# A change to a kernel

A Trainium2 kernel in Tile. Each change is traced through the code before it is run; then its result is given, and at the end why.

## The inputs

From the reference program:

~~~python
D_MODEL = 1024
BATCH = 1
SEQ = 1024
DEPTH = 2
MEM_LEN = 256
N_EVEN = (DEPTH + 1) // 2
N_ODD = DEPTH // 2
EPS = 1e-6
A_HEADS = 4
A_WIDTH = D_MODEL // 2
HEAD_DIM = A_WIDTH // A_HEADS
IDX_HEADS = 16
IDX_DIM = 64
TOPK_MAX = 256
Q_BLOCK = 128
ROPE_THETA = 500000.0
POOL_WINDOWS = (2, 4, 8, 16)
B_WIDTH = D_MODEL - A_WIDTH
POOL_GROUP = B_WIDTH // len(POOL_WINDOWS)
AB_SIZES = (A_WIDTH, A_WIDTH, A_WIDTH, B_WIDTH, IDX_HEADS * IDX_DIM, IDX_HEADS, IDX_DIM)
IN_AB = sum(AB_SIZES)
AB_SPLITS = [int(s) for s in np.cumsum(AB_SIZES)[:-1]]
D_CONV = D_MODEL
CONV_WIDTH = 31
C_HEADS = 4
C_HEAD_DIM = D_MODEL // C_HEADS
D_FF = -(-8 * D_MODEL // (3 * 256)) * 256
kernel_name = 'hybrid_dsa_pool_conformer_trunk'
_drawn_inputs = setup_inputs
def setup_inputs(seed: int = 0) -> dict:
    key = jax.random.key(seed)
    ks = iter(jax.random.split(key, 40))
    def dense(shape, fan_in):
        return jax.random.normal(next(ks), shape, jnp.float32) * fan_in ** -0.5
    def gain(shape):
        return 1.0 + 0.05 * jax.random.normal(next(ks), shape, jnp.float32)
    def bias(shape):
        return 0.02 * jax.random.normal(next(ks), shape, jnp.float32)
    return {
        'x': jax.random.normal(next(ks), (BATCH, SEQ, D_MODEL), jnp.float32),
        'mem': jax.random.normal(next(ks), (BATCH, MEM_LEN, D_MODEL), jnp.float32),
        'norm_mix': gain((DEPTH, D_MODEL)),
        'norm_cross': gain((DEPTH, D_MODEL)),
        'norm_mem': gain((DEPTH, D_MODEL)),
        'norm_ffn': gain((DEPTH, D_MODEL)),
        'w_in_ab': dense((N_EVEN, D_MODEL, IN_AB), D_MODEL),
        'a_q_norm': gain((N_EVEN, HEAD_DIM)),
        'a_k_norm': gain((N_EVEN, HEAD_DIM)),
        'pool_w': dense((N_EVEN, len(POOL_WINDOWS), POOL_GROUP, POOL_GROUP), POOL_GROUP),
        'pool_scale': gain((N_EVEN, B_WIDTH)),
        'w_out_ab': dense((N_EVEN, D_MODEL, D_MODEL), D_MODEL),
        'conv_w_in': dense((N_ODD, D_MODEL, 2 * D_CONV), D_MODEL),
        'conv_b_in': bias((N_ODD, 2 * D_CONV)),
        'conv_dw_w': dense((N_ODD, CONV_WIDTH, D_CONV), CONV_WIDTH),
        'conv_dw_b': bias((N_ODD, D_CONV)),
        'conv_ln_g': gain((N_ODD, D_CONV)),
        'conv_ln_b': bias((N_ODD, D_CONV)),
        'conv_w_out': dense((N_ODD, D_CONV, D_MODEL), D_CONV),
        'cross_wq': dense((DEPTH, D_MODEL, D_MODEL), D_MODEL),
        'cross_wk': dense((DEPTH, D_MODEL, D_MODEL), D_MODEL),
        'cross_wv': dense((DEPTH, D_MODEL, D_MODEL), D_MODEL),
        'cross_q_norm': gain((DEPTH, C_HEAD_DIM)),
        'cross_k_norm': gain((DEPTH, C_HEAD_DIM)),
        'cross_wo': dense((DEPTH, D_MODEL, D_MODEL), D_MODEL),
        'ffn_w_gate': dense((DEPTH, D_MODEL, D_FF), D_MODEL),
        'ffn_w_up': dense((DEPTH, D_MODEL, D_FF), D_MODEL),
        'ffn_w_down': dense((DEPTH, D_FF, D_MODEL), D_FF),
    }
def setup_inputs(seed=0):
    import zlib
    import numpy as np
    out = dict(_drawn_inputs(seed))
    spreads = {}
    factors = {'norm_cross': 8.0,
     'norm_mem': 5.986,
     'a_q_norm': 8.0,
     'a_k_norm': 8.0,
     'conv_b_in': 5.572,
     'conv_dw_b': 3.254,
     'conv_ln_b': 6.386,
     'cross_q_norm': 8.0,
     'cross_k_norm': 8.0}
    for name, (base, spread) in spreads.items():
        noise = np.random.default_rng([zlib.crc32(name.encode()), seed]).standard_normal(out[name].shape)
        drawn = base * np.exp(spread * noise) if base else spread * noise
        out[name] = __import__('jax').numpy.asarray(drawn.astype(out[name].dtype))
    for name, factor in factors.items():
        out[name] = (out[name] * factor).astype(out[name].dtype)
    return out
~~~

## The kernel

This version passes the check below. Parts that the changes do not touch are left out, as marked.

~~~python
import math
from contextlib import ExitStack, contextmanager
import numpy as np
import concourse.bass as bass
import concourse.tile as tile
from concourse import mybir
from concourse.masks import make_identity
from concourse._compat import with_exitstack
F32 = mybir.dt.float32
F32R = mybir.dt.float32r
U32 = mybir.dt.uint32
I32 = mybir.dt.int32
AF = mybir.ActivationFunctionType
ALU = mybir.AluOpType
AX = mybir.AxisListType
P = 128
T = 1024
D = 1024
NK = D // P
HALF = 512
EPS = 1e-6
TOPK = 256
FILL = -3.4028234663852886e38
NEG = -1.0e37
NF = 22
MEM = 256
TAPS = 31
WINDOWS = (2, 4, 8, 16)
V_MIX, V_CROSS, V_MEM, V_FFN = 0, 16, 32, 48
V_AQ, V_AK, V_PS = 64, 65, 66
V_CB, V_DW, V_DB, V_LG, V_LB = 70, 86, 86 + 248, 342, 350
V_CQ, V_CK = 358, 362
NV = 366
@with_exitstack
def trunk_kernel(ctx: ExitStack, tc: tile.TileContext, io, dbg=None):
    nc = tc.nc
    uid = [0]
    def nm(s):
        uid[0] += 1
        return f"{s}_{uid[0]}"
    def pool(stack, name, **kw):
        return stack.enter_context(tc.tile_pool(name=name, bufs=1, reuse_waits="tile", **kw))
    PSUM = bass.MemoryType.PSUM
    cpool = ctx.enter_context(tc.tile_pool(name="const", bufs=1))
    com = pool(ctx, "common")
    dpool = ctx.enter_context(tc.tile_pool(name="spill", bufs=1, space=bass.MemoryType.DRAM))
    ps = pool(ctx, "ps", space=PSUM)
    def A(shape=(P, 1024), dt=F32, name="a"):
        return com.tile(list(shape), dt, tag="A", bufs=24, name=nm(name))
    def H(tag, shape=(P, 512), dt=F32):
        return com.tile(list(shape), dt, tag=tag, bufs={"sq": 3, "acc": 2, "xt": 3}[tag], name=nm(tag))
    def tiny(n=4, dt=F32, name="t"):
        return cpool.tile([P, 8], dt, tag="tiny", bufs=32, name=nm(name))[:, :n]
    def G(shape=(P, 512), name="g"):
        return ps.tile(list(shape), F32, tag="G", bufs=3, name=nm(name))
    def B(shape=(P, 512), name="b"):
        return ps.tile(list(shape), F32, tag="B", bufs=1, name=nm(name))
    def tap(name, ap):
        if dbg is not None and name in dbg:
            nc.sync.dma_start(dbg[name], ap)
    vecs = cpool.tile([P, NV], F32, name="vecs")
    nc.sync.dma_start(vecs, io["vecs"])
    ident = cpool.tile([P, P], F32, name="ident")
    make_identity(nc, ident)
    ones = cpool.tile([P, 1], F32, name="ones")
    nc.vector.memset(ones, 1.0)
    neghalf = cpool.tile([P, 8], F32, name="neghalf")
    nc.vector.memset(neghalf, -0.5)
    def vcol(c):
        return vecs[:, c:c + 1]
    def hs(half):
        return slice(half * HALF, (half + 1) * HALF)
    def tk(t):
        return slice(t * P, (t + 1) * P)
    def split(hi, lo, src, lo_eng=None):
        nc.scalar.activation(hi, src, AF.Copy)
        (lo_eng or nc.vector).tensor_tensor(lo, src, hi.bitcast(F32), op=ALU.subtract)
    class Stream:
        def __init__(self, alloc, ahead):
            self.src, self.alloc, self.ahead, self.made, self.at = [], alloc, ahead, [], 0
        def add(self, src, shape=(NK, P), eng=None):
            self.src.append((src, shape, eng))
        def _make(self):
            src, shape, eng = self.src[len(self.made)]
            n = shape[0] * shape[1]
            raw = com.tile([P] + list(shape), F32, tag="raw", bufs=2, name=nm("raw"))
            nc.sync.dma_start(raw, src)
            w = self.alloc(n)
            hi, lo = (w[:, i].rearrange("p (a b) -> p a b", b=shape[1]) for i in range(2))
            split(hi, lo, raw, eng)
            self.made.append((hi, lo))
        def prefetch(self, n):
            while len(self.made) < min(len(self.src), self.at + n):
                self._make()
        def next(self):
            self.prefetch(1 + self.ahead)
            w = self.made[self.at]
            self.made[self.at] = None
            self.at += 1
            return w
    W = Stream(lambda n: com.tile([P, 2, n], F32R, tag="w", bufs=4, name=nm("w")), 2)
    PL = nc.gpsimd
    def add_kv(l, eng):
        for m in range(NK):
            W.add(io["wk"][l, m], eng=eng)
        for n in range(2):
            for kp in range(4):
                W.add(io["wv"][l, n, kp], (2, HALF), eng)
    add_kv(0, PL)
    W.add(io["w_ikw"], (NK, 80), PL)
    for m in range(8):
        W.add(io["w0"][m], eng=PL)
    for m in (19, 18, 17, 16, 8, 9, 10, 11, 12, 13, 14, 15):
        W.add(io["w0"][m], eng=PL)
    for kp in range(4):
        W.add(io["w0v"][kp], (2, HALF), PL)
    add_kv(1, None)
    def add_ffn(l, chunks):
        for f in chunks:
            W.add(io["w_gate"][l, f])
            W.add(io["w_up"][l, f])
    def add_each(w):
        for m in range(w.shape[0]):
            W.add(w[m])
    def add_cross(l):
        for w in ("wq", "wq", "wo", "wo"):
            add_each(io[w][l])
    TAIL = [(f, f + 1) for f in range(18, NF, 2)]
    add_each(io["w_out"])
    add_cross(0)
    add_ffn(0, range(NF))
    add_ffn(0, TAIL[0])
    add_each(io["conv_in"][:12])
    add_ffn(0, range(TAIL[1][0], NF))
    add_each(io["conv_in"][12:])
    add_each(io["conv_in"][:12])
    add_each(io["conv_out"])
    add_each(io["conv_in"][12:])
    add_each(io["wq"][1])
    add_each(io["conv_out"])
    for w in ("wq", "wo", "wo"):
        add_each(io[w][1])
    add_ffn(1, range(NF))
    def mm3(out, lhs, rhs, first, last):
        (lh, ll), (rh, rl) = lhs, rhs
        nc.tensor.matmul(out, lh, rh, start=first, stop=False)
        nc.tensor.matmul(out, lh, rl, start=False, stop=False)
        nc.tensor.matmul(out, ll, rh, start=False, stop=last)
    def gemm_tile(out, w, xs, half, order=range(NK), cut=slice(None)):
        hi, lo = w
        for n, k in enumerate(order):
            xh, xl = xs(k, half)
            mm3(out, (hi[:, k], lo[:, k]), (xh[:, cut], xl[:, cut]), n == 0, n == NK - 1)
    def rstd_of(ss, n, inv, post=None):
        ms, rs = tiny(n, name="ms"), tiny(n, name="rs")
        nc.vector.tensor_scalar(ms, ss, inv, EPS, op0=ALU.mult, op1=ALU.add)
        nc.gpsimd.tensor_tensor(rs, ms, neghalf[:, :n], op=ALU.pow)
        if post is not None:
            nc.vector.tensor_scalar_mul(rs, rs, post)
        return rs
    def token_sums(out, src, n):
        for t in range(n // P):
            nc.tensor.matmul(out[:, t:t + 1], src[:, tk(t)], ones, start=True, stop=True)
    def broadcast(out, rs, cols):
        for i, c in enumerate(cols):
            nc.tensor.matmul(out[:, tk(i)], rs[:, c:c + 1].to_broadcast([P, P]), ident, start=True, stop=True)
    def sum_squares(src, n):
        acc = H("acc")
        for k in range(NK):
            d = acc if k == 0 else H("sq")
            nc.scalar.activation(d[:, :n], src(k), AF.Square)
            if k:
                nc.vector.tensor_tensor(acc[:, :n], acc[:, :n], d[:, :n], op=ALU.add)
        return acc
    def rms(src, n, gcol, dst):
        acc = sum_squares(src, n)
        nt = n // P
        st = B(name="st")
        token_sums(st, acc, n)
        rs = rstd_of(st[:, :nt], nt, 1.0 / D)
        bc = B(name="bc")
        broadcast(bc, rs, range(nt))
        for k in range(NK):
            t = H("xt")
            nc.vector.scalar_tensor_tensor(t[:, :n], src(k), vcol(gcol + k), bc[:, :n], op0=ALU.mult, op1=ALU.mult)
            hi, lo = dst(k)
            split(hi, lo, t[:, :n])
    def pairs(name):
        made = {}
        def get(k, half):
            if (k, half) not in made:
                made[k, half] = A((P, 2, HALF), F32R, name)
            t = made[k, half]
            return t[:, 0], t[:, 1]
        return get
    def normer(h, gcol, name):
        xn = pairs(name)
        return xn, lambda half: rms(lambda k: h(k, half), HALF, gcol, lambda k: xn(k, half))
    def ordered(tile_of, after=None):
        ws = {}
        for lo in (0, 4):
            for half in range(2):
                for m in range(lo, lo + 4):
                    if m not in ws:
                        ws[m] = W.next()
                    tile_of(m, half, ws[m])
                    if half:
                        del ws[m]
                if lo and after:
                    after(half)
    def load_mem(new):
        mem = [new((P, 4, MEM), F32, "mem") for _ in range(2)]
        for i in range(2):
            nc.sync.dma_start(mem[i], io["memT"][:, 4 * i:4 * i + 4])
        return mem
    def norm_mem(l, mem, new):
        mh = [new((P, 4, MEM), F32R, "mh") for _ in range(2)]
        ml = [new((P, 4, MEM), F32R, "ml") for _ in range(2)]
        rms(lambda k: mem[k // 4][:, k % 4], MEM, V_MEM + 8 * l,
            lambda k: (mh[k // 4][:, k % 4], ml[k // 4][:, k % 4]))
        return mh, ml
# ... lines 222 to 247 left out
    def cross_v(l, mhl, v):
        mh, ml = mhl
        for n in range(2):
            ws = [W.next() for _ in range(4)]
            for t in range(2):
                p = G(name="pv")
                for k in range(NK):
                    w = ws[k // 2]
                    mm3(p, (mh[k // 4][:, k % 4, tk(t)], ml[k // 4][:, k % 4, tk(t)]),
                        (w[0][:, k % 2], w[1][:, k % 2]), k == 0, k == NK - 1)
                nc.scalar.activation(v[t][:, hs(n)], p, AF.Copy)
                yield
    kvd = [[dpool.tile([P, T], F32, name=f"kvd{l}{i}") for i in range(4)] for l in range(2)]
    def kv_spilled(l, mhl, new=A, stat=G):
        kT = [new((P, 4, MEM), F32, "kT") for _ in range(2)]
        yield from cross_k(l, mhl, kT, stat)
        for i in range(2):
            nc.sync.dma_start(kvd[l][i], kT[i].rearrange("p a b -> p (a b)"))
        v = [new((P, T), F32, "cv") for _ in range(2)]
        yield from cross_v(l, mhl, v)
        for i in range(2):
            nc.sync.dma_start(kvd[l][2 + i], v[i])
    def kv_load(l, right):
        kvp = pool(right, f"kv{l}", side="right")
        kv = [kvp.tile([P, T], F32, name=nm("kv")) for i in range(4)]
        for i in range(4):
            nc.sync.dma_start(kv[i], kvd[l][i])
        return [t.rearrange("p (a b) -> p a b", b=MEM) for t in kv[:2]], kv[2:]
    def mixer0(right):
        st = ExitStack()
        psx = pool(st, "psx0", space=PSUM)
        def X(name="px"):
            return psx.tile([P, 1024], F32, tag="X", bufs=2, name=nm(name))
        p0 = ExitStack()
        mp = pool(p0, "mem0")
        def M(shape, dt, name):
            return mp.tile(list(shape), dt, name=nm(name))
# ... lines 285 to 287 left out
        for half in range(2):
            for k in range(NK):
                nc.sync.dma_start(xt[k][:, hs(half)], io["xT"][:, k, hs(half)])
        xn, norm = normer(lambda k, half: xt[k][:, hs(half)], V_MIX, "xn")
        mhl = norm_mem(0, mem, M)
        norm(0)
        for i, _ in enumerate(kv_spilled(0, mhl, M, B)):
            if i == 7:
                norm(1)
        p0.close()
        scp = pool(st, "scores")
        p1 = ExitStack()
        ikp = pool(p1, "indexer")
        ciq, siq = (ikp.tile([P, T], F32, name=n) for n in ("ciq", "siq"))
        ikh, ikl = (ikp.tile([P, T], F32R, name=n) for n in ("ikh", "ikl"))
# ... lines 303 to 306 left out
        for half in range(2):
# ... lines 308 to 312 left out
        def iq_gemm(m):
            w = W.next()
            pa, pb = G(name="pia"), G(name="pib")
            gemm_tile(pa[:, :256], w, xn, 0, cut=slice(256, 512))
            gemm_tile(pb, w, xn, 1)
            iq = A((P, T - TOPK), name="iq")
            nc.scalar.activation(iq[:, :256], pa[:, :256], AF.Copy)
            nc.scalar.activation(iq[:, 256:], pb, AF.Copy)
            return iq
        iqs = iq_gemm(0)
        iw = cpool.tile([P, 8, 16], F32, name="iw")
# ... lines 324 to 337 left out
        QI = T - TOPK
        lo64, hi64 = slice(0, 64), slice(64, 128)
        sc = {i: scp.tile([P, (i + 1) * P], F32, name=f"sc{i}") for i in range(2, 8)}
        for m in range(8):
# ... lines 342 to 347 left out
            stk = [A((P, QI), F32R, "stk") for _ in range(2)]
            for j, (own, other) in enumerate(((lo64, hi64), (hi64, lo64))):
                nc.scalar.activation(stk[j][own], iq[own], AF.Copy)
                nc.vector.tensor_tensor(stk[j][other], iq[own], stk[j][own].bitcast(F32), op=ALU.subtract)
            if m < 7:
                iqs = iq_gemm(m + 1)
            for i in range(2, 8):
                nk = (i + 1) * P
                for j, own in enumerate((lo64, hi64)):
                    q0 = i * P - TOPK
                    p = X("psc")
                    for c in range(0, nk, 512):
                        n = min(512, nk - c)
                        nc.tensor.matmul(p[:, c:c + n], stk[j][:, q0:q0 + P], ikh[:, c:c + n], start=True, stop=False)
                        last = nc.tensor.matmul(p[:, c:c + n], stk[j][own, q0:q0 + P], ikl[own, c:c + n], start=False, stop=True)
                    r = ikp.tile([P, nk], F32, tag="r", bufs=3, name=nm("r"))
                    nc.scalar.activation(r, p[:, :nk], AF.Relu)
# ... lines 365 to 375 left out
        BATCH = ((5, 6, 7), (2, 3, 4))
        keyp = pool(st, "keys")
        junk = [keyp.tile([P, T], U16, name=f"junk{i}") for i in range(2)]
        key = {i: keyp.tile([P, (i + 1) * P], U16, name=f"key{i}") for i in range(2, 8)}
# ... lines 380 to 383 left out
        def top_k(bt):
            n = len(bt)
            def col(dt, name):
                return cpool.tile([P, n], dt, name=nm(name))
            cnt, cand, flip, low, sgn, off = (col(d, nme) for d, nme in (
                (F32, "cnt"), (U32, "cand"), (U32, "flip"), (F32, "low"), (F32, "sgn"), (F32, "off")))
            def count(data, scalar, out=cnt):
                for b, i in enumerate(bt):
                    turn[0] ^= 1
                    nc.vector.tensor_scalar(junk[turn[0]][:, :(i + 1) * P], data(i), scalar(b), None, op0=ALU.is_ge,
                                            op1=ALU.add, accum_out=out[:, b:b + 1])
            def at(t):
                return lambda b: t[:, b:b + 1].bitcast(F32)
            def upper(i):
                return key[i].bitcast(BF16)
            count(upper, lambda b: 0.0)
            nc.vector.tensor_scalar(flip.bitcast(I32), cnt, float(TOPK), -1.0, op0=ALU.is_lt, op1=ALU.mult)
            nc.vector.tensor_scalar(cand, flip, 1 << 30, None, op0=ALU.bitwise_xor)
            for bit in range(30, 15, -1):
                count(upper, at(cand))
# ... lines 404 to 406 left out
                else:
                    nc.vector.tensor_tensor(cand, flip, cand, op=ALU.bitwise_xor)
            nc.vector.tensor_scalar(flip, cand, 1, None, op0=ALU.bitwise_and)
            nc.vector.tensor_scalar(sgn, flip, -2.0, 1.0, op0=ALU.mult, op1=ALU.add)
            nc.vector.tensor_scalar(off, flip, 65535.0, None, op0=ALU.mult)
            nc.vector.tensor_scalar(cand, cand, 0xFFFF0000, None, op0=ALU.bitwise_and)
            for b, i in enumerate(bt):
                nk = (i + 1) * P
                turn[0] ^= 1
# ... lines 416 to 432 left out
            count(lambda i: sc[i], at(cand))
            return {i: (at(cand)(b), cnt[:, b:b + 1]) for b, i in enumerate(bt)}
        p2 = ExitStack()
        pp = pool(p2, "proj")
        cqk, sqk = (pp.tile([32, T], F32, name=n) for n in ("cqk", "sqk"))
        nc.sync.dma_start(cqk, io["rope_q"][0])
        nc.sync.dma_start(sqk, io["rope_q"][1])
        poolw = pp.tile([P, 4, P], F32, name="poolw")
        nc.sync.dma_start(poolw, io["pool_w"])
        poolrc = pp.tile([P, 4, 16], F32, name="poolrc")
        nc.sync.dma_start(poolrc, io["pool_rc"])
        rsq = cpool.tile([P, 8, 4], F32, name="rsq")
        qd = dpool.tile([P, 8, 4, P], F32, name="qd")
        bd = [dpool.tile([P, T], F32, name=f"bd{h}") for h in range(4)]
        def ptile(name):
            return pp.tile([P, T], F32, tag="t", bufs=3, name=nm(name))
        def rope(t):
            for half in range(2):
                sh = H("xt")[:32]
                th = t[:32, hs(half)]
                nc.vector.stream_shuffle(sh, th, swap16)
                nc.gpsimd.tensor_tensor(th, th, cqk[:, hs(half)], op=ALU.mult)
                nc.gpsimd.tensor_tensor(sh, sh, sqk[:, hs(half)], op=ALU.mult)
                nc.vector.tensor_tensor(th, th, sh, op=ALU.add)
        kT, v, wins = [], [], []
        def pool_in(g):
            u = ptile("qk")
            w = W.next()
            for half in range(2):
                p = G(name="pu")
                gemm_tile(p, w, xn, half)
                nc.scalar.activation(u[:, hs(half)], p, AF.Copy)
# ... lines 465 to 474 left out
            def out():
                p = X("pb")
                for half in range(2):
                    nc.tensor.matmul(p[:, hs(half)], poolw[:, g], cur[:, hs(half)], start=True, stop=True)
                nc.scalar.activation(u, p, AF.Copy, scale=vcol(V_PS + g))
                tap(f"b{g}", u)
                nc.sync.dma_start(bd[g], u)
            return out
        def head_in(which, hd):
# ... lines 484 to 486 left out
            for half in range(2):
# ... lines 488 to 493 left out
                token_sums(ss, sq, HALF)
                rss.append(rstd_of(ss[:, :4], 4, 1.0 / P, post=P ** -0.5 if which else None))
            rope(t)
            def out():
# ... lines 498 to 511 left out
        todo += [lambda c=c, hd=hd: head_in(c, hd) for c in range(2) for hd in range(4)]
        out = None
        for start in todo:
            nxt = start()
# ... lines 516 to 533 left out
        p4 = ExitStack()
        ap = pool(p4, "attend")
        diag = cpool.tile([P, P], F32, name="diag")
        nc.gpsimd.memset(diag, 0.0)
        nc.gpsimd.affine_select(diag, diag, pattern=[[-1, P]], compare_op=ALU.is_ge, fill=NEG, base=0, channel_multiplier=1)
        oa = [[(A((P, 2, HALF), F32R, "oh"), A((P, 2, HALF), F32R, "ol")) for _ in range(2)] for _ in range(2)]
        def softmax(i, hd, bias, qb, small):
# ... lines 541 to 543 left out
            for c in range(0, nk, 512):
                n = min(512, nk - c)
                nc.tensor.matmul(p[:, c:c + n], qb[:, hd], kT[hd][:, c:c + n], start=True, stop=True)
            l = ap.tile([P, nk], F32, tag="L", bufs=4, name=nm("L"))
            if bias is None:
                if i:
                    nc.vector.tensor_copy(l[:, :P], p[:, :P])
# ... lines 551 to 561 left out
        def values(i, hd, l, po):
            for k0 in range(0, i + 1, 4):
                n = min(4, i + 1 - k0)
                pt = G((P, 4, P), name="pt")
                for kt in range(n):
                    nc.tensor.transpose(pt[:, kt], l[:, tk(k0 + kt)], ident)
                pT = H("xt", (P, 4, P))
                nc.scalar.activation(pT[:, :n], pt[:, :n], AF.Copy)
                for kt in range(n):
                    kk = k0 + kt
                    nc.tensor.matmul(po[:, hd], v[kk // 2][:, kk % 2, tk(hd)], pT[:, kt], start=kk == 0, stop=kk == i)
        def attend(i, bias):
            qb = ap.tile([P, 4, P], F32, tag="qb", bufs=3, name=nm("qb"))
            nc.sync.dma_start(qb, qd[:, i])
            small = [tiny(4, name=n) for n in ("mx", "nb", "sm", "rc")]
            for hd in range(4):
                l = softmax(i, hd, bias, qb, small)
                for f in behind:
                    f()
                behind.clear()
                next(fill, None)
                behind.append(lambda hd=hd, l=l: block_values(i, hd, l))
        def block_values(i, hd, l):
            if hd == 0:
                block[0] = B((P, 4, P), name="po")
            values(i, hd, l, block[0])
            if hd == 3:
                half, c = i // 4, tk(i % 4)
                for hp in range(2):
                    oh, ol = oa[half][hp]
                    split(oh[:, :, c], ol[:, :, c], block[0][:, 2 * hp:2 * hp + 2])
        behind, block = [], [None]
        for i in range(2):
            attend(i, None)
        for bt in BATCH:
            found = top_k(bt)
            for i in bt:
                v256, least = found[i]
                nk = (i + 1) * P
                e, pre = junk[0].bitcast(BF16)[:, :nk], junk[1][:, :nk]
                nc.vector.tensor_scalar(e, sc[i], v256, None, op0=ALU.is_equal)
                nc.vector.tensor_tensor_scan(pre, e, e, 0.0, op0=ALU.add, op1=ALU.max)
                al = cpool.tile([P, 1], F32, name=nm("al"))
# ... lines 605 to 608 left out
                tap(f"bias{i}", sc[i])
                attend(i, sc[i])
        for f in behind:
            f()
# ... lines 613 to 618 left out
        ht = [hp.tile([P, T], F32, name=nm("h")) for _ in range(NK)]
        def h(m, half):
            return ht[m][:, hs(half)]
        kv = kv_load(0, right)
        ob = pairs("ob")
        for g in range(4):
            b = com.tile([P, T], F32, tag="raw", bufs=2, name=nm("b"))
# ... lines 626 to 628 left out
        def osrc(k, half):
            if k >= 4:
                return ob(k, half)
            oh, ol = oa[half][k // 2]
            return oh[:, k % 2], ol[:, k % 2]
        hn, norm = normer(h, V_CROSS, "hn")
        def out_tile(m, half, w):
            xr = H("xt")
            nc.sync.dma_start(xr, io["xT"][:, m, hs(half)])
            p = G(name="pw")
            gemm_tile(p, w, osrc, half, [4, 5, 6, 7, 0, 1, 2, 3])
            nc.vector.tensor_tensor(h(m, half), p, xr, op=ALU.add)
        ordered(out_tile, norm)
        return hst, h, hn, kv
    def X(shape=(P, 512), name="px"):
        return psx[0].tile(list(shape), F32, tag="X", bufs=4, name=nm(name))
    def cross(l, hn, kv):
# ... lines 646 to 648 left out
        work = []
        def q(half, between=None):
            for hd in range(4):
                qg = A((P, 2, HALF), name="qg")
                acc = H("acc")
                for j in range(2):
                    p = G(name="pq")
                    gemm_tile(p, W.next(), hn, half)
                    nc.scalar.activation(qg[:, j], p, AF.Copy, scale=vcol(V_CQ + 2 * l + j))
                    d = H("sq") if j else acc
                    nc.scalar.activation(d, p, AF.Square)
                nc.vector.tensor_tensor(acc, acc, d, op=ALU.add)
                ss = B(name="ss")
                token_sums(ss, acc, HALF)
                ready[hd, half] = qg, rstd_of(ss[:, :4], 4, 1.0 / 256, post=256 ** -0.5)
                if between and hd in between:
                    next(between[hd], None)
        def softmax(hd, half, pe):
            qg, rs = ready.pop((hd, half))
            mx, nb, sm, rc = (tiny(4, name=n) for n in ("mx", "nb", "sm", "rc"))
            for tp in range(2):
                lg = X((P, 2, MEM), name="lg")
                for tt in range(2):
                    for j in range(2):
                        m = 2 * hd + j
                        nc.tensor.matmul(lg[:, tt], qg[:, j, tk(2 * tp + tt)], kT[m // 4][:, m % 4],
                                         start=j == 0, stop=j == 1)
                t2 = slice(2 * tp, 2 * tp + 2)
                nc.vector.tensor_reduce(mx[:, t2], lg, axis=AX.X, op=ALU.max)
                nc.vector.scalar_tensor_tensor(nb[:, t2], mx[:, t2], -1.0, rs[:, t2], op0=ALU.mult, op1=ALU.mult)
                for tt in range(2):
                    t = 2 * tp + tt
                    nc.scalar.activation(pe[:, t], lg[:, tt], AF.Exp, scale=rs[:, t:t + 1], bias=nb[:, t:t + 1],
                                         accum_out=sm[:, t:t + 1])
                nc.vector.reciprocal(rc[:, t2], sm[:, t2])
                for t in range(2 * tp, 2 * tp + 2):
                    nc.gpsimd.tensor_scalar(pe[:, t], pe[:, t], rc[:, t:t + 1], 1.0, op0=ALU.mult, op1=ALU.mult)
        def values(hd, half, pe, pT):
            for mc in range(2):
                pt = X((P, 4, P), name="cpt")
                for t in range(4):
                    nc.tensor.transpose(pt[:, t], pe[:, t, tk(mc)], ident)
                nc.vector.tensor_copy(pT[:, mc], pt.rearrange("p a b -> p (a b)"))
            for j in range(2):
                po = X(name="po")
                for mc in range(2):
                    nc.tensor.matmul(po, v[mc][:, tk(2 * hd + j)], pT[:, mc], start=mc == 0, stop=mc == 1)
                split(*o(2 * hd + j, half), po)
        def attend(half, between=None):
            last = None
            for hd in range(4):
                pe, pT = A((P, 4, MEM), name="pe"), A((P, 2, HALF), name="pT")
                softmax(hd, half, pe)
                if last:
                    values(*last)
                if between and hd in between:
                    between[hd]()
                last = hd, half, pe, pT
            values(*last)
        return o, q, attend
    def residual(z, h, half):
        for m in range(NK):
            p = G(name="pr")
            gemm_tile(p, W.next(), z, half)
            nc.vector.tensor_tensor(h(m, half), h(m, half), p, op=ALU.add)
    class FFN:
        def __init__(self, l, h, xn, down):
            self.h, self.xn, self.hid, self.wgu, self.wd = h, xn, {}, {}, {}
            self.st = ExitStack()
            wdp = pool(self.st, f"wd{l}")
            self.WD = Stream(lambda n: wdp.tile([P, 2, n], F32R, tag="wd", bufs=2, name=nm("wd")), 2)
            for f in down:
                self.WD.add(io["w_down"][l, f], (1, D))
        def up(self, f, half, last):
            if f not in self.wgu:
                self.wgu[f] = W.next(), W.next()
            pg, pu = X(name="pg"), X(name="pu")
            gemm_tile(pg, self.wgu[f][0], self.xn, half)
            sl = H("xt")
            nc.scalar.activation(sl, pg, AF.Silu)
            gemm_tile(pu, self.wgu[f][1], self.xn, half)
            nc.vector.tensor_tensor(sl, pu, sl, op=ALU.mult)
            t = A((P, 2, HALF), F32R, "hid")
            split(t[:, 0], t[:, 1], sl)
            self.hid[f, half] = t
            if last:
                del self.wgu[f]
        def down(self, grp, half, last):
            for f in grp:
                if f not in self.wd:
                    self.wd[f] = self.WD.next()
            for m in range(NK):
                p = G(name="pd")
                for n, f in enumerate(grp):
                    t = self.hid[f, half]
                    mm3(p, (self.wd[f][0][:, 0, tk(m)], self.wd[f][1][:, 0, tk(m)]), (t[:, 0], t[:, 1]),
                        n == 0, n == len(grp) - 1)
                hm = self.h(m, half)
                nc.vector.tensor_tensor(hm, hm, p, op=ALU.add)
            if last:
                for f in grp:
                    del self.wd[f]
        def groups(self, chunks):
            for f0 in chunks[::2]:
                grp = (f0, f0 + 1)
                if f0 == 0:
                    for half in range(2):
                        for f in grp:
                            self.up(f, half, half)
                else:
                    for f in grp:
                        for half in range(2):
                            self.up(f, half, half)
                for half in range(2):
                    self.down(grp, half, half)
    def conv_in(xn, half, dst, tiles=range(NK), between=None):
        for m in tiles:
            wa, wg = W.next(), W.next()
            pg, pa = G(name="pg"), G(name="pa")
            gemm_tile(pg, wg, xn, half)
            sg = H("xt")
            nc.scalar.activation(sg, pg, AF.Sigmoid, bias=vcol(V_CB + 8 + m))
            gemm_tile(pa, wa, xn, half)
            nc.vector.scalar_tensor_tensor(dst(m), pa, vcol(V_CB + m), sg, op0=ALU.add, op1=ALU.mult)
            if between and m in between:
                next(between[m], None)
    def taps(cw, src, dst, by_vector, by_pool):
        def dve(m, acc):
            for s in range(TAPS):
                cut, x = src(m, s)
                wcol = vcol(V_DW + 8 * (TAPS - 1 - s) + m)
                if s == 0:
                    nc.vector.tensor_scalar_mul(acc, x, wcol)
                else:
                    nc.vector.scalar_tensor_tensor(acc[:, cut], x, wcol, acc[:, cut], op0=ALU.mult, op1=ALU.add)
                yield
            nc.scalar.activation(dst(m), acc, AF.Identity, bias=vcol(V_DB + m))
        def gps(m, acc, pr):
            for s in range(TAPS):
                cut, x = src(m, s)
                wcol = vcol(V_DW + 8 * (TAPS - 1 - s) + m)
                if s == 0:
                    nc.scalar.activation(acc, x, AF.Copy, scale=wcol)
                else:
                    d = pr[s % len(pr)][:, cut]
                    nc.scalar.activation(d, x, AF.Copy, scale=wcol)
                    nc.gpsimd.tensor_tensor(acc[:, cut], acc[:, cut], d, op=ALU.add)
                yield
            nc.scalar.activation(dst(m), acc, AF.Identity, bias=vcol(V_DB + m))
        def chain(steps):
            for g in steps:
                yield from g
        lanes = [chain([dve(m, cw[0][:, j]) for m in by_vector[j]]) for j in range(2)]
        lanes.append(chain([gps(m, cw[1][:, 0], (cw[1][:, 1], cw[2][:, 0])) for m in by_pool]))
        while lanes:
            lanes = [g for g in lanes if next(g, lanes) is not lanes]
    def layer_norm(src, dst):
        acc = H("acc")
        nc.vector.tensor_tensor(acc, src(0), src(1), op=ALU.add)
        for m in range(2, NK):
            nc.vector.tensor_tensor(acc, acc, src(m), op=ALU.add)
        st = B(name="st")
        token_sums(st, acc, HALF)
        mu = tiny(4, name="mu")
        nc.vector.tensor_scalar_mul(mu, st[:, :4], 1.0 / D)
        yield
        bc = B(name="bmu")
        broadcast(bc, mu, range(4))
        for m in range(NK):
            nc.vector.tensor_tensor(src(m), src(m), bc, op=ALU.subtract)
        acc = sum_squares(src, HALF)
        st = B(name="st")
        token_sums(st, acc, HALF)
        rs = rstd_of(st[:, :4], 4, 1.0 / D)
        yield
        bc = B(name="brs")
        broadcast(bc, rs, range(4))
        for m in range(NK):
            t = H("xt")
            nc.vector.tensor_tensor(t, src(m), bc, op=ALU.mult)
            nc.scalar.activation(t, t, AF.Silu, scale=vcol(V_LG + m), bias=vcol(V_LB + m))
            split(*dst(m), t)
    stop = (dbg or {}).get("stop", 99)
    def finish(h, half):
        for m in range(NK):
            nc.sync.dma_start(io["out"][:, m, hs(half)], h(m, half))
    def done(h):
        for half in range(2):
            finish(h, half)
    PAD = TAPS - 1
    @contextmanager
    def later(n):
        at = tc.cur_priority
        tc.cur_priority = at + n
        yield
        tc.cur_priority = at
    right, pst = ExitStack(), ExitStack()
    hst, h, hn, kv = mixer0(right)
    if stop <= 1:
        done(h)
        hst.close()
        return right.close()
    psx = [pool(pst, "psx", space=PSUM)]
    o, q, attend = cross(0, hn, kv)
    for half in range(2):
        q(half)
        attend(half)
    right.close()
    xf, norm = normer(h, V_FFN, "xf")
    for half in range(2):
        residual(o, h, half)
        norm(half)
    if stop <= 2:
        done(h)
        hst.close()
        return pst.close()
    hd = [dpool.tile([P, T], F32, name=f"hd{m}") for m in range(NK)]
    xc, cnorm = normer(h, V_MIX + 8, "xc")
    def after0(half):
        cnorm(half)
        for m in range(NK):
            nc.sync.dma_start(hd[m][:, hs(half)], h(m, half))
    t1, late = TAIL[0], TAIL[1:]
    F = FFN(0, h, xf, [f for f in range(t1[0])] + 2 * [f for t in TAIL for f in t])
    F.groups(range(t1[0]))
    for t in TAIL:
        for f in t:
            F.up(f, 0, True)
        F.down(t, 0, True)
    for f in t1:
        F.up(f, 1, True)
    after0(0)
    F.down(t1, 1, True)
    cw = [A((P, 2, HALF), name="cw") for _ in range(3)]
    for t in cw:
        nc.gpsimd.memset(t[:, 0, :1], 0.0)
    glu = [A((P, 2, HALF), name="glu") for _ in range(4)]
    def glu0(m):
        return glu[m // 2][:, m % 2]
    conv_in(xc, 0, glu0, range(6))
    for t in late:
        for f in t:
            F.up(f, 1, True)
        F.down(t, 1, True)
    after0(1)
    conv_in(xc, 0, glu0, range(6, NK))
    gh = cw[2][:, 1, :NK * PAD].rearrange("p (m t) -> p m t", t=PAD)
    for m in range(NK):
        nc.scalar.activation(gh[:, m], glu0(m)[:, HALF - PAD:], AF.Copy)
    with later(3000):
        taps(cw, lambda m, s: (slice(s, HALF), glu0(m)[:, :HALF - s]), glu0, ((1, 3, 7), (2, 5)), (0, 4, 6))
    F.st.close()
    hst.close()
    hst = ExitStack()
    hp = pool(hst, "h1")
    ha = [hp.tile([P, HALF], F32, name=nm("ha")) for _ in range(NK)]
    gb = [hp.tile([P, PAD + HALF], F32, tag="hb", bufs=NK, name=nm("gb")) for _ in range(NK)]
    kv = kv_load(1, right)
    for m in range(NK):
        nc.scalar.activation(gb[m][:, :PAD], gh[:, m], AF.Copy)
    def glu1(m):
        return gb[m][:, PAD:]
    z = pairs("z")
    ln = layer_norm(glu0, lambda m: z(m, 0))
    conv_in(xc, 1, glu1, range(6), {3: ln, 4: ln, 5: ln})
    hb = [hp.tile([P, PAD + HALF], F32, tag="hb", bufs=NK, name=nm("hb"))[:, :HALF] for _ in range(NK)]
    def h(m, half):
        return (ha, hb)[half][m]
    def conv_out(half):
        for m in range(NK):
            xr = H("xt")
            nc.sync.dma_start(xr, hd[m][:, hs(half)])
            p = G(name="pc")
            gemm_tile(p, W.next(), z, half)
            nc.vector.tensor_tensor(h(m, half), p, xr, op=ALU.add)
    hn, norm = normer(h, V_CROSS + 8, "hn")
    o, q, attend = cross(1, hn, kv)
    conv_out(0)
    norm(0)
    conv_in(xc, 1, glu1, range(6, NK))
    with later(2000):
        taps(cw, lambda m, s: (slice(0, HALF), gb[m][:, PAD - s:PAD - s + HALF]), glu1, ((1, 4, 7), (2, 6)), (0, 3, 5))
    ln = layer_norm(glu1, lambda m: z(m, 1))
    q(0, {1: ln, 2: ln, 3: ln})
    def second():
        conv_out(1)
        norm(1)
    attend(0, {1: second})
    q(1)
    attend(1)
    right.close()
    xf, norm = normer(h, V_FFN + 8, "xf")
    for half in range(2):
        residual(o, h, half)
        norm(half)
    F = FFN(1, h, xf, range(NF))
    F.groups(range(20))
    for half in range(2):
        for f in (20, 21):
            F.up(f, half, half)
        F.down((20, 21), half, half)
        finish(h, half)
    F.st.close()
    hst.close()
    pst.close()
def _blocks(w):
    k, m = w.shape
    return w.reshape(k // P, P, m // P, P).transpose(2, 1, 0, 3)
def _moving(w):
    n = w.shape[1]
    return w.reshape(4, 2, P, n // 512, 512).transpose(3, 0, 2, 1, 4)
def _cols(v):
    return v.reshape(-1, P).T
def _rope_tables(rot, rows):
    half = rot // 2
    inv = np.power(np.float32(500000.0), -np.arange(half, dtype=np.float32) * np.float32(2.0) / np.float32(rot))
    ang = np.arange(T, dtype=np.float32)[None, :] * inv.astype(np.float32)[:, None]
    cos, sin = np.cos(ang).astype(np.float32), np.sin(ang).astype(np.float32)
    c, s = np.ones((rows, T), np.float32), np.zeros((rows, T), np.float32)
    for r in range(0, rows, 64 if rot == 16 else 32):
        c[r:r + half], c[r + half:r + rot] = cos, cos
        s[r:r + half], s[r + half:r + rot] = -sin, sin
    return np.stack([c, s])
def host_arrays(x, mem, norm_mix, norm_cross, norm_mem, norm_ffn, w_in_ab, a_q_norm, a_k_norm, pool_w, pool_scale,
                w_out_ab, conv_w_in, conv_b_in, conv_dw_w, conv_dw_b, conv_ln_g, conv_ln_b, conv_w_out, cross_wq,
                cross_wk, cross_wv, cross_q_norm, cross_k_norm, cross_wo, ffn_w_gate, ffn_w_up, ffn_w_down):
    w = w_in_ab[0]
    a = {}
    a["xT"] = x[0].T.reshape(NK, P, T).transpose(1, 0, 2)
    a["memT"] = mem[0].T.reshape(NK, P, MEM).transpose(1, 0, 2)
    a["vecs"] = np.concatenate(
        [_cols(v) for v in (norm_mix, norm_cross, norm_mem, norm_ffn, a_q_norm, a_k_norm, pool_scale, conv_b_in,
                            conv_dw_w, conv_dw_b, conv_ln_g, conv_ln_b, cross_q_norm, cross_k_norm)], axis=1)
    a["w0"] = _blocks(np.concatenate([w[:, 2048:3072], w[:, 512:1024], w[:, 0:512], w[:, 1536:2048]], axis=1))
    a["w0v"] = _moving(w[:, 1024:1536])[0]
    a["w_ikw"] = np.concatenate([w[:, 3088:3152], w[:, 3072:3088]], axis=1).reshape(NK, P, 80).transpose(1, 0, 2)
    a["pool_w"] = pool_w[0].transpose(1, 0, 2)
    t = np.arange(16)
    a["pool_rc"] = np.broadcast_to(
        np.stack([(1.0 / np.minimum(t + 1, n)).astype(np.float32) for n in WINDOWS]), (P, 4, 16))
    a["rope_i"] = _rope_tables(16, P)
    a["rope_q"] = _rope_tables(32, 32)
    a["w_out"] = _blocks(w_out_ab[0])
    ci = _blocks(conv_w_in[0])
    a["conv_in"] = np.stack([ci[:NK], ci[NK:]], axis=1).reshape(2 * NK, P, NK, P)
    a["conv_out"] = _blocks(conv_w_out[0])
    a["wq"] = np.stack([_blocks(v) for v in cross_wq])
    a["wk"] = np.stack([_blocks(v) for v in cross_wk])
    a["wv"] = np.stack([_moving(v) for v in cross_wv])
    a["wo"] = np.stack([_blocks(v) for v in cross_wo])
    a["w_gate"] = np.stack([_blocks(v) for v in ffn_w_gate])
    a["w_up"] = np.stack([_blocks(v) for v in ffn_w_up])
    a["w_down"] = ffn_w_down.reshape(2, NF, P, D)
    return {k: np.ascontiguousarray(v) for k, v in a.items()}
def build(arrays, dbg_shapes=None, stop=99):
    import concourse.bacc as bacc
    nc = bacc.Bacc("TRN2", target_bir_lowering=False, num_devices=1)
    io = {k: nc.dram_tensor(f"in_{k}", v.shape, mybir.dt.from_np(v.dtype), kind="ExternalInput").ap()
          for k, v in arrays.items()}
    io["out"] = nc.dram_tensor("out_0_dram", (P, NK, T), F32, kind="ExternalOutput").ap()
    dbg = {"stop": stop}
    for k, shape in (dbg_shapes or {}).items():
        dbg[k] = nc.dram_tensor(f"dbg_{k}", shape, F32, kind="ExternalOutput").ap()
    with tile.TileContext(nc, schedule_with_timeline_sim=True) as tc:
        trunk_kernel(tc, io, dbg)
    return nc
def kernel(**inputs):
    from concourse.bass_utils import run_bass_kernel_spmd
    arrays = host_arrays(**{k: np.asarray(v) for k, v in inputs.items()})
    nc = build(arrays)
    r = run_bass_kernel_spmd(nc, [{f"in_{k}": v for k, v in arrays.items()}], core_ids=[0])
    out = r.results[0]["out_0_dram"]
    return np.ascontiguousarray(out.transpose(1, 0, 2).reshape(D, T).T).reshape(1, T, D)
~~~

## The check

Each version is built for the chip and then run in the instruction-level simulator with its race detector on. The run must end, and the outputs must be finite and agree with the reference within bounds. A version can fail by a data race, a semaphore race, a deadlock, NaN or inf, wrong values, a read of memory that it has not written, or a refusal by the build. The simulator fills memory that was never written with NaN and refuses most reads of bytes that still belong to an earlier tile. Tile gives a tile its slot at its first write; tiles of one tag take their slots in the order in which the code first writes them, while other ready work may be reordered; a deadlock over slots is found when the kernel is built.

## Change 1, to the kernel above

~~~diff
--- before.py
+++ after.py
@@ -130,17 +130,20 @@
     add_cross(0)
     add_ffn(0, range(NF))
     add_ffn(0, TAIL[0])
-    add_each(io["conv_in"][:12])
+    C1, C2, C3 = CC = 5, 6, 5
+    add_each(io["conv_in"][:2 * C1])
     add_ffn(0, range(TAIL[1][0], NF))
-    add_each(io["conv_in"][12:])
-    add_each(io["conv_in"][:12])
+    add_each(io["conv_in"][2 * C1:])
+    add_each(io["conv_in"][:2 * C3])
     add_each(io["conv_out"])
-    add_each(io["conv_in"][12:])
+    add_each(io["conv_in"][2 * C3:])
     add_each(io["wq"][1])
+    add_each(io["wo"][1])
     add_each(io["conv_out"])
-    for w in ("wq", "wo", "wo"):
-        add_each(io[w][1])
-    add_ffn(1, range(NF))
+    add_each(io["wq"][1])
+    add_ffn(1, range(2))
+    add_each(io["wo"][1])
+    add_ffn(1, range(2, NF))
     def mm3(out, lhs, rhs, first, last):
         (lh, ll), (rh, rl) = lhs, rhs
         nc.tensor.matmul(out, lh, rh, start=first, stop=False)
@@ -719,10 +722,10 @@
             self.WD = Stream(lambda n: wdp.tile([P, 2, n], F32R, tag="wd", bufs=2, name=nm("wd")), 2)
             for f in down:
                 self.WD.add(io["w_down"][l, f], (1, D))
-        def up(self, f, half, last):
+        def up(self, f, half, last, new=None):
             if f not in self.wgu:
                 self.wgu[f] = W.next(), W.next()
-            pg, pu = X(name="pg"), X(name="pu")
+            pg, pu = (new or X)(name="pg"), (new or X)(name="pu")
             gemm_tile(pg, self.wgu[f][0], self.xn, half)
             sl = H("xt")
             nc.scalar.activation(sl, pg, AF.Silu)
@@ -748,13 +751,14 @@
             if last:
                 for f in grp:
                     del self.wd[f]
-        def groups(self, chunks):
+        def groups(self, chunks, started=False):
             for f0 in chunks[::2]:
                 grp = (f0, f0 + 1)
                 if f0 == 0:
                     for half in range(2):
                         for f in grp:
-                            self.up(f, half, half)
+                            if half or not started:
+                                self.up(f, half, half)
                 else:
                     for f in grp:
                         for half in range(2):
@@ -871,13 +875,14 @@
     t1, late = TAIL[0], TAIL[1:]
     F = FFN(0, h, xf, [f for f in range(t1[0])] + 2 * [f for t in TAIL for f in t])
     F.groups(range(t1[0]))
-    for t in TAIL:
-        for f in t:
-            F.up(f, 0, True)
-        F.down(t, 0, True)
-    for f in t1:
-        F.up(f, 1, True)
-    after0(0)
+    ups = [(f, 0) for t in TAIL for f in t] + [(f, 1) for f in t1]
+    downs = list(TAIL)
+    for n, (f, half) in enumerate(ups):
+        F.up(f, half, True)
+        if n >= 2 and n % 2 == 0:
+            F.down(downs.pop(0), 0, True)
+            if not downs:
+                after0(0)
     F.down(t1, 1, True)
     cw = [A((P, 2, HALF), name="cw") for _ in range(3)]
     for t in cw:
@@ -885,13 +890,16 @@
     glu = [A((P, 2, HALF), name="glu") for _ in range(4)]
     def glu0(m):
         return glu[m // 2][:, m % 2]
-    conv_in(xc, 0, glu0, range(6))
+    C1, C2, C3 = CC
+    conv_in(xc, 0, glu0, range(C1))
     for t in late:
         for f in t:
             F.up(f, 1, True)
+        if t == late[-1]:
+            conv_in(xc, 0, glu0, range(C1, C2))
         F.down(t, 1, True)
     after0(1)
-    conv_in(xc, 0, glu0, range(6, NK))
+    conv_in(xc, 0, glu0, range(C2, NK))
     gh = cw[2][:, 1, :NK * PAD].rearrange("p (m t) -> p m t", t=PAD)
     for m in range(NK):
         nc.scalar.activation(gh[:, m], glu0(m)[:, HALF - PAD:], AF.Copy)
@@ -910,7 +918,7 @@
         return gb[m][:, PAD:]
     z = pairs("z")
     ln = layer_norm(glu0, lambda m: z(m, 0))
-    conv_in(xc, 1, glu1, range(6), {3: ln, 4: ln, 5: ln})
+    conv_in(xc, 1, glu1, range(C3), {2: ln, 3: ln, 4: ln})
     hb = [hp.tile([P, PAD + HALF], F32, tag="hb", bufs=NK, name=nm("hb"))[:, :HALF] for _ in range(NK)]
     def h(m, half):
         return (ha, hb)[half][m]
@@ -925,24 +933,26 @@
     o, q, attend = cross(1, hn, kv)
     conv_out(0)
     norm(0)
-    conv_in(xc, 1, glu1, range(6, NK))
+    conv_in(xc, 1, glu1, range(C3, NK))
     with later(2000):
         taps(cw, lambda m, s: (slice(0, HALF), gb[m][:, PAD - s:PAD - s + HALF]), glu1, ((1, 4, 7), (2, 6)), (0, 3, 5))
     ln = layer_norm(glu1, lambda m: z(m, 1))
     q(0, {1: ln, 2: ln, 3: ln})
-    def second():
-        conv_out(1)
-        norm(1)
-    attend(0, {1: second})
+    xf, fnorm = normer(h, V_FFN + 8, "xf")
+    attend(0)
+    residual(o, h, 0)
+    fnorm(0)
+    conv_out(1)
+    norm(1)
     q(1)
     attend(1)
     right.close()
-    xf, norm = normer(h, V_FFN + 8, "xf")
-    for half in range(2):
-        residual(o, h, half)
-        norm(half)
     F = FFN(1, h, xf, range(NF))
-    F.groups(range(20))
+    for f in range(2):
+        F.up(f, 0, False, G)
+    residual(o, h, 1)
+    fnorm(1)
+    F.groups(range(20), True)
     for half in range(2):
         for f in (20, 21):
             F.up(f, half, half)
~~~

### Trace

1. The diff, hunk by hunk.
 - Stream order: `C1, C2, C3 = CC = 5, 6, 5` replaces the fixed cut 12 in the `conv_in` adds. Late weights are re-ordered to `wq, wo, conv_out, wq, ffn1[0:2], wo, ffn1[2:]`. Tags `raw` (bufs=2) and `w` (bufs=4).
 - `up` gains `new`, so `pg`/`pu` may come from `G` (PSUM tag G, bufs=3) instead of `X`.
 - `groups` gains `started`, which skips half 0 of chunks 0 and 1.
 - Layer-0 tail: ups and downs interleave. Tags A (`hid`, `xc`), `wd`, `w`, G.
 - First conv: `range(C1)`, then `range(C1, C2)` inside the late loop, then `range(C2, NK)`. Tag A (`glu`).
 - Second conv: `range(C3)` with `between` at 2, 3, 4, then `range(C3, NK)`.
 - Layer-1 order: `residual(o, h, 0)` and `fnorm(0)` move before `conv_out(1)`. Two `F.up(f, 0, False, G)` are issued before `residual(o, h, 1)`.

2. Names. `C1, C2, C3 = CC = 5, 6, 5` binds both targets to the same tuple, and `C1, C2, C3 = CC` later rebinds the same integers in the same function. The second `xf, fnorm` is bound before `F = FFN(1, h, xf, range(NF))`. No name is unbound.

3. Does the layer-0 tail draw its weights in the order added?
 - `TAIL` is [(18,19),(20,21)]. `groups(range(18))` uses 0..17.
 - `ups` is (18,0),(19,0),(20,0),(21,0),(18,1),(19,1). Each passes `last=True`, so `del self.wgu[f]` makes the second visit to 18 draw again.
 - The stream holds 18..21 from `add_ffn(0, range(NF))`, then 18,19 from `TAIL[0]`. These agree.
 - n=2 does `F.down((18,19), 0, True)`; both hid tiles were made at n=0,1. n=4 does `F.down((20,21), 0, True)`, with hid from n=2,3; then `downs` is empty and `after0(0)` runs once.
 - After the loop `F.down(t1, 1, True)` uses 18,19 of half 1.
 - The WD list ends 18,19,20,21,18,19,20,21, and the draws are 18,19 / 20,21 / 18,19 / 20,21. The order matches.
 - `after0(0)` reads h half 0 only after both of its tail downs. That read is complete.

4. The convs. The first conv draws 10 tiles (m=0..4), then gate/up for 20 and 21, then 2 tiles (m=5), then 4 (m=6,7). The stream gives `[:10]`, ffn 20..21, `[10:]` (6 tiles). The second conv draws 10, then eight `conv_out`, then 6. The stream gives `[:10]`, `conv_out`, `[10:]`. Both agree. The three `between` steps at 2, 3, 4 advance `ln` past two yields and then to its end, and m=4 is the last of `range(5)`, so z half 0 is written before `conv_out(0)`.

5. Do the 24 A slots hold in the first conv?
 - Live at the half-1 ups of 20, 21: xf half 1 (8), xc half 0 (8), cw (3), and glu[0..2] (3, since m=4 opens glu[2]). That is 22, and two hid make 24.
 - m=5 writes glu[2], which is already open. glu[3] opens only at m=6, after the hid and xf half 1 are finished with.
 - `after0(1)` writes xc half 1 into slots freed by xf half 1. The count closes at exactly 24.

6. Layer 1, draw order: `q(0)` takes 8 wq, `residual(o, h, 0)` 8 wo, `conv_out(1)` 8, `q(1)` 8 wq, `up(0,0)` and `up(1,0)` 4 tiles (gate0, up0, gate1, up1), `residual(o, h, 1)` 8 wo, and then `groups` continues from f=2. The stream has the same order, so no weight is mismatched.

7. A slots in layer 1. During `norm(1)`: z half 1 (8), xf half 0 (8), hn half 1 (8), 24 in all, with o half 0 already consumed by `residual(o, h, 0)`. The left-out lines of `cross` hide how `o` is allocated; the printed use `o(2 * hd + j, half)` fits that reading, but nothing below depends on it.

8. PSUM for the new ups: `(new or X)(name="pg")` takes `G`, whose default shape is (P, 512) fp32, 2 KiB, one bank. Two of three G slots are live in one `up`, and both are read by ACT or DVE in the same call. This closes.

9. How long do the four `w` tiles of chunks 0 and 1 live?
 - `F.up(f, 0, False, G)` passes `last=False`, so `self.wgu[0]` and `self.wgu[1]` remain.
 - `F.groups(range(20), True)` reaches `if half or not started:` and runs only `self.up(f, 1, 1)` for f=0,1. There `if f not in self.wgu` is false, so the same gate0, up0, gate1, up1 tiles are read again by `gemm_tile(pg, self.wgu[f][0], self.xn, half)` and `gemm_tile(pu, self.wgu[f][1], self.xn, half)`.
 - Each tile is thus in use until its half-1 matmuls, which are traced after `residual(o, h, 1)` and `fnorm(1)`.
 - The allocator is `com.tile([P, 2, n], F32R, tag="w", bufs=4, ...)`. Four tiles fill four slots.

10. Question: what slot does the first wo tile of `residual(o, h, 1)` get?
 - It is the fifth `w` tile counted from gate0. `split(hi, lo, raw, eng)` performs its first write and needs a slot.
 - Tiles before gate0 (the last wq of `q(1)`) held slots that gate0..up1 took over, since first writes in one tag follow code order. So wo0 must wait for one of gate0, up0, gate1 or up1 to be released.
 - The earliest, gate0, is released after the `up(0, 1)` matmuls.

11. Question: can `up(0, 1)` run ahead of wo0, as reorderable ready work?
 - It reads `self.xn(k, 1)`, which is xf half 1, written by `fnorm(1)`.
 - `fnorm(1)` runs `rms` over `h(k, 1)`. Its `sum_squares` reads all eight h tiles of half 1, after the adds in `residual(o, h, 1)`: `nc.vector.tensor_tensor(h(m, half), h(m, half), p, op=ALU.add)`.
 - Those adds need p from `gemm_tile(p, W.next(), z, half)`, with the wo tiles wo0..wo7.
 - The cycle is: wo0 write → release of gate0 → `up(0,1)` matmul → xf half 1 → h half 1 → residual matmul with wo0. No schedule breaks it.

12. Does the earlier code also hold four tiles past a fifth? In the old `groups`, half 0 and half 1 of chunks 0 and 1 follow each other. Prefetched tiles 5 and 6 wait for gate0, but `up(0,1)` needs only xf, which was complete beforehand. `ordered` holds four at once, and its half-1 call releases them before the next four are needed; its `after(half)` draws no weights. So holding four is harmless there. The new fault is the eight weight draws placed between the two uses.

13. Does anything fail earlier? The draws agree, no shape changes, and no operand reaches an illegal memory. SBUF pools are not enlarged. Tile supplies dependencies for the moved accesses, so no race appears. The slot cycle stops the build before any simulation.

14. Weighing: steps 9 to 11 give a slot cycle in tag `w` that holds on every schedule, and the other places close. The forecast is a deadlock over slots found when the kernel is built.

Verdict before the run: it deadlocks (chance of passing: 3 in 100).

### Result

The version deadlocked.

~~~text
DeadlockException: Deadlock detected!
Tile w_2557_16314 (needed by I-16315, InstActivation from kernel.py::76) is waiting for a slot of tag 'w' of pool 'common' (bufs=4); all of that tag's slots are held by w_2484_15953, w_2487_15985, w_2549_16248, w_2551_16253.
Tile raw_2565_16379 (needed by I-16380, InstDMACopy from kernel.py::87) is waiting for a slot of tag 'raw' of pool 'common' (bufs=2); all of that tag's slots are held by raw_2556_16312, raw_2558_16317.
If the tiles on a line above must be live at the same time, raise bufs= for their tag or give some of them another tag.
  line 1028, in kernel: nc = build(arrays)
  line 1022, in build: with tile.TileContext(nc, schedule_with_timeline_sim=True) as tc:
~~~

## Trying a fix

Steps 9 to 11 found it: w_2484, w_2487, w_2549 and w_2551 are gate0, up0, gate1 and up1; w_2557 is wo0's split tile. The raw line follows: raw_2556 and raw_2558 hold wo0 and wo1, while raw_2565 is wo2. A second draw frees the slots.

~~~diff
--- before.py
+++ after.py
@@ -144,5 +144,5 @@
     add_ffn(1, range(2))
     add_each(io["wo"][1])
-    add_ffn(1, range(2, NF))
+    add_ffn(1, range(NF))
     def mm3(out, lhs, rhs, first, last):
         (lh, ll), (rh, rl) = lhs, rhs
@@ -950,5 +950,5 @@
     F = FFN(1, h, xf, range(NF))
     for f in range(2):
-        F.up(f, 0, False, G)
+        F.up(f, 0, True, G)
     residual(o, h, 1)
     fnorm(1)
~~~

With `True`, the half-0 calls drop chunks 0 and 1, so wo0 waits only for matmuls that need xf half 0. The half-1 calls draw the four tiles again, and `range(NF)` supplies them after wo, in gate, up order. No pool grows; the A tiles count 18 at `fnorm(1)`: xf 16 and hid 2. The main risk is a later fault that the deadlock hid. Chance of passing: 90 in 100.

The patched version passed the check.

The run confirms the cycle and shows no second fault; the patched version was not run on a chip. The patch cures the fault. It gives up only the reuse of four tiles, whose loads and splits now happen twice. The layer-0 tail already passes `True`, and no printed line needs the same mending.

## Why change 1 failed

The message names the four tiles that hold the slots, and the code shows their last readers, the half-1 matmuls of chunks 0 and 1. Before the change, `groups` ran both halves of chunks 0 and 1 back to back with xf complete, so no `W.next()` outside the FFN stood between the two reads. Both edits are needed: without the longer `add_ffn` the half-1 calls would draw the wrong chunks.

On a chip. The build stops while the instructions are being ordered, so no program exists and nothing reaches a chip.

The trace in hindsight. The forecast was right, and by the true cause; steps 9 to 11 decided it.

Step 7 overcounts, without harm: hn half 1 is first written after `rms` has read all of h half 1, so `conv_out(1)` has by then finished with z half 1, and the tiles it names come to 16, not 24. It leans on the left-out `cross` lines for `o`, as it says itself; nothing later rests on it.

The trace leaves out that prefetch asks for the first `wo` tile already inside `up(1, 0)`, which changes nothing. The pass of the patched version shows that no other fault of the change stood behind the slot cycle in the check.

To carry over. When a change puts first writes of other tiles of the same tag between two uses of held tiles, count the held tiles against `bufs` and check whether the later use depends on those other tiles.
